# Fold-column layout in the raw-weight multiply: low gain and bias columns moved beside the high ones, PSUM sums added on the Vector engine, buffers resized

A Trainium2 kernel in raw Bass, reviewed for correctness before it was run.

## The reference

~~~python
import jax, jax.numpy as jnp
from jax import lax
import numpy as np
D_MODEL = 1024
BATCH = 1
SEQ = 256
DEPTH = 2
N_META = 16
N_MIXERS = 2
D_FF = 2816
CONV_WIDTH = 3
GLA_HEADS = 4
GLA_DK = D_MODEL // 2
GLA_DV = D_MODEL
GLA_HEAD_K = GLA_DK // GLA_HEADS
GLA_HEAD_V = GLA_DV // GLA_HEADS
GLA_GATE_RANK = 16
GLA_GATE_NORMALIZER = 16.0
GLA_CHUNK = 64
DEEPNORM_ALPHA = (2.0 * DEPTH) ** 0.25
DEEPNORM_BETA = (8.0 * DEPTH) ** -0.25
LN_EPS = 1e-5
RMS_EPS = 1e-6
N_CONV_LAYERS = (DEPTH + 1) // 2
N_GLA_LAYERS = DEPTH // 2
kernel_name = "hybrid_shortconv_gla_macaron_deepnorm"
def layer_norm(x, gain, bias):
    xf = x.astype(jnp.float32)
    mu = jnp.mean(xf, axis=-1, keepdims=True)
    var = jnp.mean(jnp.square(xf - mu), axis=-1, keepdims=True)
    y = (xf - mu) * lax.rsqrt(var + LN_EPS) * gain.astype(jnp.float32) + bias.astype(jnp.float32)
    return y.astype(x.dtype)
def swiglu_ffn(h, w_in, w_out):
    gate, up = jnp.split(h @ w_in, 2, axis=-1)
    return (jax.nn.silu(gate) * up) @ w_out
def short_conv_mixer(h, w_in, w_conv, w_out):
    bgate, cgate, u = jnp.split(h @ w_in, 3, axis=-1)
    u = cgate * u
    L = u.shape[1]
    up = jnp.pad(u, ((0, 0), (CONV_WIDTH - 1, 0), (0, 0)))
    conv = w_conv[0] * up[:, 0:L]
    for tap in range(1, CONV_WIDTH):
        conv = conv + w_conv[tap] * up[:, tap:tap + L]
    return (bgate * conv) @ w_out
def gla_mixer(h, w_in, w_gate_up, b_gate, norm_w, w_out):
    bsz, L, _ = h.shape
    f32 = jnp.float32
    splits = [GLA_DK, 2 * GLA_DK, 2 * GLA_DK + GLA_DV, 2 * GLA_DK + 2 * GLA_DV]
    q, k, v, g, gz = jnp.split(h @ w_in, splits, axis=-1)
    log_a = jax.nn.log_sigmoid((gz @ w_gate_up + b_gate).astype(f32)) / GLA_GATE_NORMALIZER
    q = q.astype(f32) * (GLA_HEAD_K ** -0.5)
    k = k.astype(f32)
    v = v.astype(f32)
    pad = (-L) % GLA_CHUNK
    padw = ((0, 0), (pad, 0), (0, 0))
    q, k, v, log_a = (jnp.pad(t, padw) for t in (q, k, v, log_a))
    Lp = L + pad
    nc = Lp // GLA_CHUNK
    def to_chunks(t, d):
        return t.reshape(bsz, nc, GLA_CHUNK, GLA_HEADS, d).transpose(1, 0, 3, 2, 4)
    q = to_chunks(q, GLA_HEAD_K)
    k = to_chunks(k, GLA_HEAD_K)
    v = to_chunks(v, GLA_HEAD_V)
    b = jnp.cumsum(to_chunks(log_a, GLA_HEAD_K), axis=3)
    b_ref = b[:, :, :, GLA_CHUNK // 2:GLA_CHUNK // 2 + 1, :]
    b_last = b[:, :, :, -1:, :]
    scores = jnp.einsum('nbhik,nbhjk->nbhij', q * jnp.exp(b - b_ref), k * jnp.exp(b_ref - b))
    causal = jnp.tril(jnp.ones((GLA_CHUNK, GLA_CHUNK), dtype=bool))
    scores = jnp.where(causal, scores, 0.0)
    o_intra = jnp.einsum('nbhij,nbhjv->nbhiv', scores, v)
    q_inter = q * jnp.exp(b)
    k_state = k * jnp.exp(b_last - b)
    decay = jnp.exp(b_last[:, :, :, 0, :])
    def step(state, xs):
        qi, ks, vi, dec = xs
        o = jnp.einsum('bhck,bhkv->bhcv', qi, state)
        state = dec[..., None] * state + jnp.einsum('bhck,bhcv->bhkv', ks, vi)
        return state, o
    s0 = jnp.zeros((bsz, GLA_HEADS, GLA_HEAD_K, GLA_HEAD_V), f32)
    _, o_inter = lax.scan(step, s0, (q_inter, k_state, v, decay))
    o = (o_intra + o_inter).transpose(1, 0, 3, 2, 4).reshape(bsz, Lp, GLA_HEADS, GLA_HEAD_V)[:, pad:]
    o = o * lax.rsqrt(jnp.mean(jnp.square(o), axis=-1, keepdims=True) + RMS_EPS) * norm_w.astype(f32)
    o = o.reshape(bsz, L, GLA_DV).astype(h.dtype) * jax.nn.silu(g)
    return o @ w_out
def setup_inputs(seed: int = 0) -> dict:
    key = jax.random.key(seed)
    ks = jax.random.split(key, 16)
    nrm = jax.random.normal
    D, F = D_MODEL, D_FF
    gla_in_width = 2 * GLA_DK + 2 * GLA_DV + GLA_GATE_RANK
    return {
        "x": nrm(ks[0], (BATCH, SEQ, D), jnp.float32),
        "meta_tokens": nrm(ks[1], (N_META, D), jnp.float32),
        "ln_gain": 1.0 + 0.02 * nrm(ks[2], (DEPTH, 3, D), jnp.float32),
        "ln_bias": 0.02 * nrm(ks[3], (DEPTH, 3, D), jnp.float32),
        "ffn_w_in": nrm(ks[4], (DEPTH, 2, D, 2 * F), jnp.float32) * D ** -0.5,
        "ffn_w_out": nrm(ks[5], (DEPTH, 2, F, D), jnp.float32) * (F ** -0.5 * DEEPNORM_BETA),
        "conv_w_in": nrm(ks[6], (N_CONV_LAYERS, D, 3 * D), jnp.float32) * D ** -0.5,
        "conv_w": nrm(ks[7], (N_CONV_LAYERS, CONV_WIDTH, D), jnp.float32) * CONV_WIDTH ** -0.5,
        "conv_w_out": nrm(ks[8], (N_CONV_LAYERS, D, D), jnp.float32) * (D ** -0.5 * DEEPNORM_BETA),
        "gla_w_in": nrm(ks[9], (N_GLA_LAYERS, D, gla_in_width), jnp.float32) * D ** -0.5,
        "gla_w_gate_up": nrm(ks[10], (N_GLA_LAYERS, GLA_GATE_RANK, GLA_DK), jnp.float32) * GLA_GATE_RANK ** -0.5,
        "gla_b_gate": 0.01 * nrm(ks[11], (N_GLA_LAYERS, GLA_DK), jnp.float32),
        "gla_norm_w": 1.0 + 0.02 * nrm(ks[12], (N_GLA_LAYERS, GLA_HEAD_V), jnp.float32),
        "gla_w_out": nrm(ks[13], (N_GLA_LAYERS, GLA_DV, D), jnp.float32) * (GLA_DV ** -0.5 * DEEPNORM_BETA),
    }
def reference(x, meta_tokens, ln_gain, ln_bias, ffn_w_in, ffn_w_out, conv_w_in, conv_w, conv_w_out,
              gla_w_in, gla_w_gate_up, gla_b_gate, gla_norm_w, gla_w_out):
    bsz = x.shape[0]
    meta = jnp.broadcast_to(meta_tokens[None].astype(x.dtype), (bsz, N_META, D_MODEL))
    h = jnp.concatenate([meta, x], axis=1)
    for i in range(DEPTH):
        h = layer_norm(DEEPNORM_ALPHA * h + 0.5 * swiglu_ffn(h, ffn_w_in[i, 0], ffn_w_out[i, 0]),
                       ln_gain[i, 0], ln_bias[i, 0])
        j = i // N_MIXERS
        if i % N_MIXERS == 0:
            mix = short_conv_mixer(h, conv_w_in[j], conv_w[j], conv_w_out[j])
        else:
            mix = gla_mixer(h, gla_w_in[j], gla_w_gate_up[j], gla_b_gate[j], gla_norm_w[j], gla_w_out[j])
        h = layer_norm(DEEPNORM_ALPHA * h + mix, ln_gain[i, 1], ln_bias[i, 1])
        h = layer_norm(DEEPNORM_ALPHA * h + 0.5 * swiglu_ffn(h, ffn_w_in[i, 1], ffn_w_out[i, 1]),
                       ln_gain[i, 2], ln_bias[i, 2])
    return h[:, N_META:]
_drawn_inputs = setup_inputs
def setup_inputs(seed=0):
    import zlib
    import numpy as np
    out = dict(_drawn_inputs(seed))
    spreads = {}
    factors = {'gla_b_gate': 8.0, 'gla_norm_w': 8.0}
    for name, (base, spread) in spreads.items():
        noise = np.random.default_rng([zlib.crc32(name.encode()), seed]).standard_normal(out[name].shape)
        drawn = base * np.exp(spread * noise) if base else spread * noise
        out[name] = __import__('jax').numpy.asarray(drawn.astype(out[name].dtype))
    for name, factor in factors.items():
        out[name] = (out[name] * factor).astype(out[name].dtype)
    return out
~~~

## The kernel before

This version passed the check below.

Parts that the change does not touch are left out, as marked.

~~~python
from contextlib import ExitStack
import concourse.bass as bass
from concourse import mybir
F32 = mybir.dt.float32
F32R = mybir.dt.float32r
ALU = mybir.AluOpType
ACT = mybir.ActivationFunctionType
P = 128
LN_EPS = 1e-5
RMS_EPS = 1e-6
RAW = 4
RING = 8
KU = 8
FOLD = 4
def hybrid_trunk(nc, x, meta_tokens, ln_gain, ln_bias, ffn_w_in, ffn_w_out, conv_w_in, conv_w,
                 conv_w_out, gla_w_in, gla_w_gate_up, gla_b_gate, gla_norm_w, gla_w_out, out):
    _, SEQ, D = x.shape
    META = meta_tokens.shape[0]
    DEPTH = ln_gain.shape[0]
    F = ffn_w_out.shape[2]
    TAPS = conv_w.shape[1]
    RANK, DK = gla_w_gate_up.shape[1:]
    T = META + SEQ
    KD = D // P
    KF = F // P
    HEADS = DK // P
    VT = KD // HEADS
    HV = VT * P
    CH = 64
    NC = SEQ // CH
    BEFORE = NC * CH
    REST = T - BEFORE
    HALF = CH // 2
    LATE = T - P
    ALPHA = (2.0 * DEPTH) ** 0.25
    SETS = 3
    PAIRS = 4
    assert D == KU * P and META < CH // 2 and gla_norm_w.shape[1] == HV and DEPTH == 2
    FFN_IN, FFN_OUT = 2 * KF, 3 * KD
    K_PARTS = [(0, 8), (8, 16), (16, KF)]
    GLA_TILES = 1 + KD // 2 + KD // 2 + KD + KD
# ... lines 42 to 46 left out
    UNITS = at
    CONV_PARTS = (1, 2, 0)
    FFN_NORM = [0, 2, 3, 5]
    CONV_NORM, GLA_NORM = 1, 4
    LAST_NORM = 3 * DEPTH - 1
    OUT_UNIT = UNITS - KF
    TAIL = UNITS - RING
    TB = SEQ // P
    LAST_PARTS = [(0, 0, D // 2, 4), (0, D // 2, D, 5), (1, 0, D // 2, 6), (1, D // 2, 3 * D // 4, 7), (1, 3 * D // 4, D, 0)]
    LAST_OF = [[i for i, part in enumerate(LAST_PARTS) if part[0] == b] for b in range(TB)]
    LINE = 64
    CLOSE_AT = LINE // 4
    ctx = ExitStack()
    with ctx:
        def sb(name, shape, dt=F32):
            return ctx.enter_context(nc.sbuf_tensor(name, shape, dt))
        def sem(name):
            return ctx.enter_context(nc.semaphore(name))
        raw = sb("raw_weights", [P, RAW, KU * P])
        w_hi = sb("weights_hi", [P, RING, KU * P], F32R)
        w_lo = sb("weights_lo", [P, RING, KU * P], F32R)
        pad_x = sb("pad_x", [P, LINE // 2])
        x_hi_area = sb("x_hi", [P, KD, T + 48], F32R)
        x_lo_area = sb("x_lo", [P, KD, T + 48], F32R)
        x_hi, x_lo = x_hi_area[:, :, 0:T], x_lo_area[:, :, 0:T]
        def close_packed(area):
            words = area[:].rearrange("p k t -> p (k t)")
            return words[:, CLOSE_AT:CLOSE_AT + KD * SEQ].rearrange("p (k t) -> p k t", k=KD)
        x_close = close_packed(x_hi_area), close_packed(x_lo_area)
        def x_of(n_tok):
            return (x_hi, x_lo, tokens(n_tok)) if n_tok == T else (*x_close, slice(0, SEQ))
        resid = sb("resid", [P, KD, T])
        consts = sb("consts", [P, 6 * KD * 2 + TAPS * KD + VT])
        ident = sb("ident", [P, P])
        z0_hi = sb("z0_hi", [P, T], F32R)
        minus128 = sb("minus128", [P, P], F32R)
        meanD = sb("meanD", [P, P])
        meanV = sb("meanV", [P, P])
        eps = sb("eps", [P, 3])
        table_warm = sb("table_warm", [P, 1])
        shift = sb("shift", [P, T])
        total = sb("total", [P, T])
        total_sq = sb("total_sq", [P, T])
        sq = sb("sq", [P, 2, T])
        mean = sb("mean", [P, T])
        mean_sq = sb("mean_sq", [P, T])
        var = std = mean_sq
        rstd = sb("rstd", [P, T])
        scaled = sb("scaled", [P, 3, T])
        silu_g = sb("silu_g", [P, SETS, T])
        prod = sb("prod", [P, SETS, T])
        alpha_bias = sb("alpha_bias", [P, 6 * KD])
        unfolded = sb("unfolded", [P, FOLD, T])
        fold_bias = sb("fold_bias", [P, FOLD])
        with ExitStack() as inner:
            mid_hi = inner.enter_context(nc.sbuf_tensor("mid_hi", [P, KF, T], F32R))
            mid_lo = inner.enter_context(nc.sbuf_tensor("mid_lo", [P, KF, T], F32R))
        with ExitStack() as first:
            x_tok = first.enter_context(nc.sbuf_tensor("x_tok", [P, SEQ // P, D], F32))
            meta_tok = first.enter_context(nc.sbuf_tensor("meta_tok", [META, D], F32))
            const_rows = first.enter_context(nc.sbuf_tensor("const_rows", [P, P], F32))
            count = first.enter_context(nc.sbuf_tensor("count", [P, 512], mybir.dt.int32))
            idle = first.enter_context(nc.sbuf_tensor("idle", [P, 512], mybir.dt.bfloat16))
        with ExitStack() as conv:
            cu = conv.enter_context(nc.sbuf_tensor("cu", [P, 2, TAPS - 1 + T], F32))
            u_sb = conv.enter_context(nc.sbuf_tensor("u_sb", [P, 2, T], F32))
            conv_t = conv.enter_context(nc.sbuf_tensor("conv_t", [P, 2, T], F32))
            yc_hi = conv.enter_context(nc.sbuf_tensor("yc_hi", [P, KD, T], F32R))
            yc_lo = conv.enter_context(nc.sbuf_tensor("yc_lo", [P, KD, T], F32R))
        gla = ctx.enter_context(ExitStack())
        def gb(name, shape, dt=F32):
            return gla.enter_context(nc.sbuf_tensor(name, shape, dt))
        pad_y = gb("pad_y", [P, 5 * LINE // 8])
        y_hi = gb("y_hi", [P, KD, SEQ], F32R)
        y_lo = gb("y_lo", [P, KD, SEQ], F32R)
        kT = gb("kT", [P, HEADS, T])
        qT = gb("qT", [P, HEADS, SEQ])
        q_pos = gb("q_pos", [P, HEADS, SEQ])
        k_tiles = gb("k_tiles", [P, 2, NC // 2, 5, CH])
        q_late = sq[:, :, 0:LATE]
        gate_area = gb("gate_area", [P, 2, KD * SEQ])
        log_a = gate_area[:, 0, 0:HEADS * T].rearrange("p (h t) -> p h t", h=HEADS)
        soft = gate_area[:, 1, 0:HEADS * T].rearrange("p (h t) -> p h t", h=HEADS)
        o_sb = gate_area[:, 0, 0:KD * SEQ].rearrange("p (m t) -> p m t", m=KD)
        silu_out = gate_area[:, 1, 0:KD * SEQ].rearrange("p (m t) -> p m t", m=KD)
        b_sb = soft
        restart = shift
        d_ref = scaled
        d_last = gb("d_last", [P, 2, BEFORE])
        e_buf = silu_g
        e_last = gb("e_last", [P, BEFORE])
        decay = gb("decay", [P, HEADS, 2 * NC])
        vT = prod[:, 0:2, :]
        with ExitStack() as raw_stage:
            zg_hi = raw_stage.enter_context(nc.sbuf_tensor("zg_hi", [P, KD, T + 2], F32R))
            zg_lo = raw_stage.enter_context(nc.sbuf_tensor("zg_lo", [P, KD, T + 2], F32R))
        with ExitStack() as last_stage:
            z_tok = last_stage.enter_context(nc.sbuf_tensor("z_tok", [P, TB, D], F32))
            gain_row = last_stage.enter_context(nc.sbuf_tensor("gain_row", [P, D], F32))
            bias_row = last_stage.enter_context(nc.sbuf_tensor("bias_row", [P, D], F32))
            moments = last_stage.enter_context(nc.sbuf_tensor("moments", [P, TB, 3, 6], F32))
            mean_var = last_stage.enter_context(nc.sbuf_tensor("mean_var", [P, TB, 2], F32))
            tok_std = last_stage.enter_context(nc.sbuf_tensor("tok_std", [P, TB], F32))
            tok_rstd = last_stage.enter_context(nc.sbuf_tensor("tok_rstd", [P, TB], F32))
        v_tok = gb("v_tok", [P, 2, 3, HV])
        sT = gb("sT", [P, 2, 2, T])
        o_sq = gb("o_sq", [P, VT, SEQ])
        o_sum = gb("o_sum", [P, SEQ])
        rms = gb("rms", [P, HEADS, SEQ])
        y_t = q_pos
        gzT = sb("gzT", [P, T])
        gate_up = sb("gate_up", [P, DK])
        bank = [ctx.enter_context(nc.psum_tensor(f"bank{i}", [P, 512], F32)) for i in range(8)]
        raw_landed = [sem(f"raw_landed{i}") for i in range(RAW)]
        hi_split, lo_split, unit_used = sem("hi_split"), sem("lo_split"), sem("unit_used")
        rows_landed, gate_landed = sem("rows_landed"), sem("gate_landed")
        meta_landed, x_landed = sem("meta_landed"), [sem("x_landed0"), sem("x_landed1")]
        ident_zeroed, masks_set, fills_done = sem("ident_zeroed"), sem("masks_set"), sem("fills_done")
        consts_turned, consts_ready = sem("consts_turned"), sem("consts_ready")
        x_turned, first_resid = sem("x_turned"), sem("first_resid")
        idle_set, counted = sem("idle_set"), sem("counted")
        xhi_ready, xlo_ready, resid_ready = sem("xhi_ready"), sem("xlo_ready"), sem("resid_ready")
        zghi_ready, zglo_ready, fold_cols = sem("zghi_ready"), sem("zglo_ready"), sem("fold_cols")
        fold_step, fold_ready, alpha_bias_ready = sem("fold_step"), sem("fold_ready"), sem("alpha_bias_ready")
        silu_ready, prod_ready = sem("silu_ready"), sem("prod_ready")
        midhi_ready, mid_ready = sem("midhi_ready"), sem("mid_ready")
        z_ready, shift_meaned, shift_copied = sem("z_ready"), sem("shift_meaned"), sem("shift_copied")
        shifted, sq_ready, total_ready, totals_ready = sem("shifted"), sem("sq_ready"), sem("total_ready"), sem("totals_ready")
        stat_ready, mean_copied, meansq_ready = sem("stat_ready"), sem("mean_copied"), sem("meansq_ready")
        z_summed, sq_summed = sem("z_summed"), sem("sq_summed")
        mean_filled, z0_rounded = sem("mean_filled"), sem("z0_rounded")
        centred, var_ready, std_ready, rstd_ready = sem("centred"), sem("var_ready"), sem("std_ready"), sem("rstd_ready")
        scaled_ready, h_ready = sem("scaled_ready"), sem("h_ready")
        pad_zeroed, u_copied, conv_step, yc_ready = sem("pad_zeroed"), sem("u_copied"), sem("conv_step"), sem("yc_ready")
        gz_ones, gla_evac = sem("gz_ones"), sem("gla_evac")
        logits_made, logits_folded, soft_step, log_a_ready = sem("logits_made"), sem("logits_folded"), sem("soft_step"), sem("log_a_ready")
        alpha_applied, shift_off = sem("alpha_applied"), sem("shift_off")
        restart_set, scanned, diffs_ready = sem("restart_set"), sem("scanned"), sem("diffs_ready")
        exps_ready, kst_ready, decayed = sem("exps_ready"), sem("kst_ready"), sem("decayed")
        gate_zeroed = sem("gate_zeroed")
        late_step, late_ready, margin_set = sem("late_step"), sem("late_ready"), sem("margin_set")
        v_turned, v_tok_ready = sem("v_turned"), sem("v_tok_ready")
        scores_made, scores_copied, scores_masked = sem("scores_made"), sem("scores_copied"), sem("scores_masked")
# ... lines 190 to 197 left out
        POOL_LOWS = 5
        Y_CHUNKS = {19: (0, 1), 20: (2,), 21: (3,), 22: (4,), 23: (5,), 24: (6, 7)}
        SPLITS = {9: (14,), 10: (15,), 11: (16,), 12: (17,), 13: (18, 19), 14: (20,), 15: (21, 22), 16: (23,), 17: (24, 25)}
# ... lines 201 to 217 left out
        def _(sp):
            def load(n, source):
                if n >= RAW:
                    sp.wait_ge(lo_split, n + 1 - RAW)
                cols = source.shape[-1]
                dst = raw[:, n % RAW, :].rearrange("p (k c) -> p k c", c=P)[:, 0:source.shape[1], 0:cols]
                sp.dma_start(dst, source).then_inc(raw_landed[n % RAW], 16)
            def columns(w):
                return w.rearrange("(k p) n -> p k n", p=P)
# ... lines 227 to 269 left out
        def _(pool):
# ... lines 271 to 276 left out
            for source in (ln_gain.rearrange("l s (k p) -> (l s k) p", p=P),
                           ln_bias.rearrange("l s (k p) -> (l s k) p", p=P),
                           conv_w.rearrange("l s (k p) -> (l s k) p", p=P),
                           gla_norm_w.rearrange("l (k p) -> (l k) p", p=P)):
                pool.dma_start(const_rows[row:row + source.shape[0], :], source).then_inc(rows_landed, 16)
                row += source.shape[0]
            pool.wait_ge(hi_split, 1)
# ... lines 284 to 288 left out
            def add_up(q, n_tok):
                cols = tokens(n_tok)
                def chunk(mo):
# ... lines 292 to 295 left out
                    nc.gpsimd.tensor_tensor(total[:, cols], before, resid[:, slice(mo, mo + 1), cols],
                                            ALU.add).then_inc(total_ready, 1)
                    pool.wait_ge(sq_ready, KD * q + mo + 1)
                    if mo >= 2:
                        pool.wait_ge(totals_ready, (KD - 2) * q + mo - 1)
                    nc.gpsimd.tensor_tensor(total_sq[:, cols], total_sq[:, cols], sq[:, mo % 2, cols],
                                            ALU.add).then_inc(totals_ready, 1)
                for mo in range(1, KD - 1):
                    chunk(mo)
# ... lines 305 to 335 left out
            def sum_squares(h):
                pool.wait_ge(o_squared, h + 1)
                if h >= 1:
                    pool.wait_ge(ms_made, h)
                nc.gpsimd.tensor_tensor(o_sum[:], o_sq[:, 0, :], o_sq[:, 1, :], ALU.add).then_inc(o_summed, 1)
            def mask_scores(h):
                pool.wait_ge(scores_copied, 2 * h + 2)
# ... lines 343 to 375 left out
            centre(GLA_NORM, SEQ)
            pool.wait_ge(unit_used, unit0["f3"] + FOLD)
            pool.dma_start(gain_row[:], ln_gain[DEPTH - 1, 2:3, :].broadcast_to([P, D])).then_inc(row_landed, 16)
            pool.dma_start(bias_row[:], ln_bias[DEPTH - 1, 2:3, :].broadcast_to([P, D])).then_inc(row_landed, 16)
        @block.scalar
        def _(act):
# ... lines 382 to 411 left out
            def normalise(q, n_tok, late=None, early=None):
# ... lines 413 to 415 left out
                nc.scalar.activation(mean_sq[:, cols], bank[4][:, 0:n_tok], ACT.Square).then_inc(meansq_ready, 1)
                nc.scalar.activation(mean[:, cols], bank[4][:, 0:n_tok], ACT.Copy).then_inc(mean_copied, 1)
                act.wait_ge(var_ready, q + 1)
                nc.scalar.activation(std[:, cols], var[:, cols], ACT.Sqrt, bias=eps[:, 0:1]).then_inc(std_ready, 1)
# ... lines 420 to 460 left out
            def ffn(f, n0, n_tok, q, early=None):
                cols = tokens(n_tok)
                def silu(t):
                    g = KF * f + t
                    if q is not None and 2 * t < FOLD:
                        act.wait_ge(fold_ready, FOLD * q + 2 * t + 1)
                        nc.scalar.activation(silu_g[:, t % SETS, cols], unfolded[:, 2 * t, cols], ACT.Silu,
                                             bias=fold_bias[:, 2 * t:2 * t + 1]).then_inc(silu_ready, 1)
                        return
                    act.wait_ge(unit_used, n0 + 2 * t + 1)
# ... lines 471 to 536 left out
            def copy_u(m):
                if m == 0:
                    act.wait_ge(fold_ready, FOLD * FFN_NORM[0] + 2)
                    nc.scalar.activation(u_sb[:, 0, :], unfolded[:, 1, :], ACT.Identity,
                                         bias=fold_bias[:, 1:2]).then_inc(u_copied, 1)
                    return
                act.wait_ge(unit_used, n0 + 3 * m + 2)
# ... lines 544 to 556 left out
            def gate_logit_inputs():
                act.wait_ge(gz_ones, 1)
                act.wait_ge(fold_ready, FOLD * FFN_NORM[2] + 1)
                nc.scalar.activation(gzT[0:RANK, :], unfolded[0:RANK, 0, :], ACT.Identity,
                                     bias=fold_bias[0:RANK, 0:1]).then_inc(gla_evac, 1)
            ffn(2, unit0["f2"], T, FFN_NORM[1], gate_logit_inputs)
            n0 = unit0["gla"]
            def unfolded_k(j):
                act.wait_ge(fold_ready, FOLD * FFN_NORM[2] + j + 1)
                nc.scalar.activation(kT[:, j - 1, :], unfolded[:, j, :], ACT.Identity,
                                     bias=fold_bias[:, j:j + 1]).then_inc(gla_evac, 1)
            def gla_tile(j):
                act.wait_ge(unit_used, n0 + j + 1)
                ps = bank[tile_bank(j)]
                if j <= HEADS:
                    nc.scalar.activation(kT[:, j - 1, :], ps[:, 0:T], ACT.Copy).then_inc(gla_evac, 1)
                elif j <= 2 * HEADS:
                    nc.scalar.mul(qT[:, j - 1 - HEADS, :], ps[:, 0:SEQ], float(P) ** -0.5).then_inc(gla_evac, 1)
                elif j <= 2 * HEADS + KD:
                    v = j - 1 - 2 * HEADS
                    if v >= 2:
                        act.wait_ge(v_turned, v - 1)
                    nc.scalar.activation(vT[:, v % 2, :], ps[:, 0:T], ACT.Copy).then_inc(gla_evac, 1)
                else:
                    m = j - 1 - 2 * HEADS - KD
                    if m == 0:
                        act.wait_ge(exps_ready, 5 * HEADS)
                    nc.scalar.activation(silu_out[:, m, :], ps[:, 0:SEQ], ACT.Silu).then_inc(gla_evac, 1)
            def fold_logits(h):
                act.wait_ge(logits_made, h + 1)
# ... lines 587 to 689 left out
        def _(dve):
# ... lines 691 to 695 left out
            def take_shift(q, mo, n_tok):
                r = resid[:, slice(mo, mo + 1), tokens(n_tok)]
                nc.vector.tensor_tensor(r, r, shift[:, tokens(n_tok)], ALU.add).then_inc(shift_off, 1)
            def z_chunk(q, mo, n_tok):
                cols = tokens(n_tok)
# ... lines 701 to 708 left out
                if mo == 1:
# ... lines 710 to 712 left out
                    nc.vector.tensor_tensor(resid[:, 0:1, cols], resid[:, 0:1, cols], shift[:, cols],
                                            ALU.add).then_inc(shifted, 1)
                    if q in FFN_NORM:
                        take_shift(q, 1, n_tok)
                if mo >= 1 and q in FFN_NORM:
                    dve.wait_ge(shift_off, (KD - 1) * FFN_NORM.index(q) + mo)
                nc.vector.scalar_tensor_tensor(out=z, in0=bank[6 + mo % 2][:, 0:n_tok], scalar=scale, in1=z,
                                               op0=ALU.mult, op1=ALU.add).then_inc(z_ready, 1)
                if 1 <= mo < KD - 1 and q in FFN_NORM:
                    take_shift(q, mo + 1, n_tok)
            def add_total(q, mo, n_tok):
                cols = tokens(n_tok)
                dve.wait_ge(z_ready, KD * q + mo + 1)
                if mo >= 2:
                    dve.wait_ge(total_ready, (KD - 2) * q + mo - 1)
                before = resid[:, 0, cols] if mo == 1 else total[:, cols]
                nc.vector.tensor_tensor(total[:, cols], before, resid[:, mo, cols], ALU.add).then_inc(total_ready, 1)
            def add_square(q, mo, n_tok):
                cols = tokens(n_tok)
                dve.wait_ge(sq_ready, KD * q + mo + 1)
                if mo >= 2:
                    dve.wait_ge(totals_ready, (KD - 2) * q + mo - 1)
                nc.vector.tensor_tensor(total_sq[:, cols], total_sq[:, cols], sq[:, mo % 2, cols],
                                        ALU.add).then_inc(totals_ready, 1)
            def raw_columns(q):
                for what, col in ((0, T), (1, T + 1)):
                    source = consts[:, (6 * what + q) * KD:(6 * what + q + 1) * KD].rearrange("p (k o) -> p k o", o=1)
                    nc.vector.tensor_copy(zg_hi[:, :, col:col + 1], source).then_inc(fold_cols, 1)
                for what, col in ((0, T), (1, T + 1)):
                    source = consts[:, (6 * what + q) * KD:(6 * what + q + 1) * KD].rearrange("p (k o) -> p k o", o=1)
                    dve.wait_ge(fold_cols, 4 * q + 1 + what)
                    nc.vector.tensor_tensor(zg_lo[:, :, col:col + 1], source, zg_hi[:, :, col:col + 1].bitcast(F32),
                                            ALU.subtract).then_inc(fold_cols, 1)
            def raw_low(q, mo, n_tok):
                cols = tokens(n_tok)
                at = slice(mo, mo + 1)
                dve.wait_ge(zghi_ready, KD * q + mo + 1)
                nc.vector.scalar_tensor_tensor(out=zg_lo[:, at, cols], in0=resid[:, at, cols],
                                               scalar=gain_at(q, mo), in1=zg_hi[:, at, cols].bitcast(F32),
                                               op0=ALU.mult, op1=ALU.subtract).then_inc(zglo_ready, 1)
            def unfold(q, n0, u, n_tok):
                cols = tokens(n_tok)
                ps = bank[u]
                dve.wait_ge(unit_used, n0 + u + 1)
                nc.vector.scalar_tensor_tensor(out=unfolded[:, u, cols], in0=mean[:, cols], scalar=ps[:, n_tok:n_tok + 1],
                                               in1=ps[:, 0:n_tok], op0=ALU.mult, op1=ALU.subtract,
                                               reverse1=True).then_inc(fold_step, 1)
                nc.vector.tensor_copy(fold_bias[:, u:u + 1], ps[:, n_tok + 1:n_tok + 2])
                dve.wait_ge(fold_step, FOLD * q + u + 1)
                nc.vector.tensor_tensor(unfolded[:, u, cols], unfolded[:, u, cols], rstd[:, cols],
                                        ALU.mult).then_inc(fold_ready, 1)
            def normalise(q, n_tok, late=None, early=None):
                cols = tokens(n_tok)
                out_hi, out_lo, out_cols = x_of(n_tok)
                dve.wait_ge(z_ready, KD * (q + 1))
                dve.wait_ge(total_ready, (KD - 2) * (q + 1))
                nc.vector.tensor_tensor(total[:, cols], total[:, cols], resid[:, KD - 1, cols], ALU.add).then_inc(z_summed, 1)
                raw_low(q, KD - 2, n_tok)
                if q not in FFN_NORM:
                    add_square(q, KD - 2, n_tok)
                dve.wait_ge(sq_ready, KD * (q + 1))
                dve.wait_ge(totals_ready, (KD - 2) * (q + 1))
                nc.vector.tensor_tensor(total_sq[:, cols], total_sq[:, cols], sq[:, (KD - 1) % 2, cols],
                                        ALU.add).then_inc(sq_summed, 1)
                raw_low(q, KD - 1, n_tok)
                def x_low(k):
                    dve.wait_ge(xhi_ready, KD * (q + 1) + k + 1)
                    nc.vector.scalar_tensor_tensor(out=out_lo[:, k, out_cols], in0=resid[:, k, cols], scalar=ln_bias_col(q, k),
                                                   in1=out_hi[:, k, out_cols].bitcast(F32), op0=ALU.add,
                                                   op1=ALU.subtract).then_inc(xlo_ready, 1)
                dve.wait_ge(stat_ready, 2 * q + 2)
# ... lines 784 to 829 left out
            def ffn(f, n0, n_tok, q, early=None):
                cols = tokens(n_tok)
                def gate_times_up(t):
# ... lines 833 to 835 left out
                    if q is not None and 2 * t < FOLD:
                        dve.wait_ge(fold_ready, FOLD * q + 2 * t + 2)
                        nc.vector.scalar_tensor_tensor(out=prod[:, s, cols], in0=unfolded[:, 2 * t + 1, cols],
                                                       scalar=fold_bias[:, 2 * t + 1:2 * t + 2], in1=silu_g[:, s, cols],
                                                       op0=ALU.add, op1=ALU.mult).then_inc(prod_ready, 1)
                    else:
                        dve.wait_ge(unit_used, n0 + 2 * t + 2)
# ... lines 843 to 878 left out
            def last_projection():
# ... lines 880 to 882 left out
                for b in range(TB):
# ... lines 884 to 892 left out
                    for half in range(2):
# ... lines 894 to 904 left out
                        nc.vector.scalar_tensor_tensor(out=z_tok[:, b, cols], in0=z_tok[:, b, cols], scalar=tok_rstd[:, b:b + 1],
                                                       in1=bias_row[:, cols], op0=ALU.mult, op1=ALU.add).then_inc(out_ready, 1)
            dve.wait_ge(counted, 1)
            nc.vector.tensor_copy(idle[:], count[:]).then_inc(idle_set, 1)
# ... lines 909 to 932 left out
            def convolve(m):
# ... lines 934 to 951 left out
                dve.wait_ge(conv_step, done + 1)
                nc.vector.tensor_scalar(t0, cu[:, s:s + 1, 0:T], conv_col(0, mm), None, ALU.mult).then_inc(conv_step, 1)
                dve.wait_ge(conv_step, done + 2)
                nc.vector.scalar_tensor_tensor(out=t1, in0=cu[:, s:s + 1, 1:1 + T], scalar=conv_col(1, mm), in1=t0,
                                               op0=ALU.mult, op1=ALU.add).then_inc(conv_step, 1)
                dve.wait_ge(conv_step, done + 3)
                nc.vector.scalar_tensor_tensor(out=t0, in0=cu[:, s:s + 1, 2:2 + T], scalar=conv_col(2, mm), in1=t1,
                                               op0=ALU.mult, op1=ALU.add).then_inc(conv_step, 1)
                split_lo(n0 + 3 * m + 1 + RING)
                dve.wait_ge(conv_step, done + 4)
                if m == 0:
                    nc.vector.scalar_tensor_tensor(out=conv_t[:, 1, :], in0=unfolded[:, 2, :], scalar=fold_bias[:, 2:3],
                                                   in1=conv_t[:, 0, :], op0=ALU.add, op1=ALU.mult).then_inc(conv_step, 1)
                else:
                    dve.wait_ge(unit_used, n0 + 3 * m + 3)
# ... lines 967 to 993 left out
            def run_sums(h):
# ... lines 995 to 997 left out
                nc.vector.tensor_tensor_scan(out=b_sb[:, h, :], data0=restart[:], data1=log_a[:, h, :], initial=0.0,
                                             op0=ALU.mult, op1=ALU.add).then_inc(scanned, 1)
            def differences(h):
                s = h % 3
# ... lines 1002 to 1012 left out
            def late_decays(h):
                def pairs(first):
                    return decay[:, h, first:2 * NC:4].rearrange("p (a o) -> p a o", o=1).broadcast_to([P, NC // 2, CH])
                tiles = k_tiles[:, h % 2, :, :, :]
# ... lines 1017 to 1066 left out
            split_lo(n0 + 8)
            dve.wait_ge(unit_used, n0 + FOLD)
            nc.vector.memset(sT[:, :, 0, 0:META], 0.0).then_inc(margin_set, 1)
            nc.vector.memset(sT[:, :, 1, P + REST:P + 2 * REST], 0.0).then_inc(margin_set, 1)
# ... lines 1071 to 1115 left out
        def _(pe):
            def block_of(w, n, k):
                return w[:, n % RING, k * P:(k + 1) * P]
            def by_rows(ap):
                return ap.rearrange("p (i j e) -> p j i e", e=4, j=4)
            def multiply(ps, n, source, cols, k0=0, k1=KU, first=True, last=True, ready=None, before_last=None, middles=()):
                hi, lo = source
                walk = by_rows if ps.shape[-1] == T else lambda ap: ap
                into = walk(ps)
                if ready is None and before_last is None and not middles:
# ... lines 1126 to 1131 left out
                    for k in range(k0, k1):
                        mm = nc.tensor.matmul(into, block_of(w_hi, n, k - k0), walk(lo[:, k, cols]), start=False,
                                              stop=last and k == k1 - 1)
                    mm.then_inc(unit_used, 1)
                    return
                pe.wait_ge(lo_split, n + 1)
                for k in range(k0, k1):
# ... lines 1139 to 1141 left out
                        before_last()
                    for at, extra in middles:
                        if k == at:
                            extra()
                    w_h, w_l = block_of(w_hi, n, k - k0), block_of(w_lo, n, k - k0)
                    nc.tensor.matmul(into, w_h, walk(hi[:, k, cols]), start=first and k == k0, stop=False)
                    nc.tensor.matmul(into, w_h, walk(lo[:, k, cols]), start=False, stop=False)
                    mm = nc.tensor.matmul(into, w_l, walk(hi[:, k, cols]), start=False, stop=last and k == k1 - 1)
                mm.then_inc(unit_used, 1)
            def mean_total(q, n_tok):
                pe.wait_ge(z_summed, q + 1)
                nc.tensor.matmul(bank[4][:, 0:n_tok], meanD[:], total[:, tokens(n_tok)], start=True,
                                 stop=True).then_inc(stat_ready, 1)
            def mean_squares(q, n_tok):
                pe.wait_ge(sq_summed, q + 1)
                nc.tensor.matmul(bank[5][:, 0:n_tok], meanD[:], total_sq[:, tokens(n_tok)], start=True,
                                 stop=True).then_inc(stat_ready, 1)
            def multiply_raw(n0, q, n_tok):
                cols = slice(T - n_tok, T + 2)
                def part(u, k0, k1):
                    ps = bank[u][:, 0:n_tok + 2]
                    for k in range(k0, k1):
                        pe.wait_ge(zglo_ready, KD * q + k + 1)
                        w_h, w_l = block_of(w_hi, n0 + u, k), block_of(w_lo, n0 + u, k)
                        nc.tensor.matmul(ps, w_h, zg_hi[:, k, cols], start=k == 0, stop=False)
                        nc.tensor.matmul(ps, w_h, zg_lo[:, k, cols], start=False, stop=False)
                        mm = nc.tensor.matmul(ps, w_l, zg_hi[:, k, cols], start=False, stop=k == KD - 1)
                    if k1 == KD:
                        mm.then_inc(unit_used, 1)
                pe.wait_ge(lo_split, n0 + 1)
                pe.wait_ge(fold_cols, 4 * (q + 1))
                part(0, 0, 5)
                mean_total(q, n_tok)
                mean_squares(q, n_tok)
                part(0, 5, KD - 1)
                pe.wait_ge(lo_split, n0 + 2)
                part(1, 0, KD - 1)
                part(0, KD - 1, KD)
                part(1, KD - 1, KD)
                for u in range(2, FOLD):
                    pe.wait_ge(lo_split, n0 + u + 1)
                    part(u, 0, KD)
                pe.wait_ge(mean_copied, q + 1)
                pe.wait_ge(var_ready, q + 1)
            def out_projection(q, n0, k_parts, source, ready, n_tok):
                shift_in = 0 if source[0].shape[2] == T else T - n_tok
                src_cols = slice(tokens(n_tok).start - shift_in, T - shift_in)
                cols = tokens(n_tok)
                parts = len(k_parts)
# ... lines 1191 to 1238 left out
            def first_multiply(n):
# ... lines 1240 to 1247 left out
                for k in range(KD):
                    mm = nc.tensor.matmul(ps, block_of(w_lo, n, k), x_hi[:, k, :], start=False, stop=k == KD - 1)
                mm.then_inc(unit_used, 1)
            def warm_up(count):
                for _ in range(count):
                    nc.tensor.matmul(bank[KD - 1][:], idle[:, 0:P], idle[:], start=True, stop=True)
            def last_projection():
# ... lines 1255 to 1269 left out
                for k in range(KF - RING):
                    pe.wait_ge(lo_split, OUT_UNIT + k + 1)
                    pe.wait_ge(mid_ready, 3 * KF + k + 1)
                    for i in range(len(LAST_PARTS)):
                        mm = accumulate(k, i, False)
                    mm.then_inc(unit_used, 1)
                for k in range(KF - RING, KF):
                    pe.wait_ge(lo_split, OUT_UNIT + k + 1)
                    pe.wait_ge(mid_ready, 3 * KF + k + 1)
                    for i in LAST_OF[0]:
                        mm = accumulate(k, i, k == KF - 1)
                mm.then_inc(last_made, len(LAST_OF[0]))
                for i in LAST_OF[1]:
                    for k in range(KF - RING, KF):
                        mm = accumulate(k, i, k == KF - 1)
                    mm.then_inc(last_made, 1)
            def turn_constants():
                n_rows = consts.shape[1]
# ... lines 1288 to 1296 left out
            for k in range(KD):
# ... lines 1298 to 1303 left out
                for b in range(SEQ // P):
                    mm = nc.tensor.transpose(bank[k][:, META + b * P:META + (b + 1) * P], x_tok[:, b, chunk_cols], ident[:])
                mm.then_inc(x_turned, 1)
            ffn(0, unit0["f0"], T, None)
            n0 = unit0["conv"]
# ... lines 1309 to 1330 left out
            def turn_v(v):
# ... lines 1332 to 1335 left out
                for b in range(BEFORE // P):
                    mm = nc.tensor.transpose(bank[7][:, b * P:(b + 1) * P], vT[:, v % 2, b * P:(b + 1) * P], ident[:])
                mm.then_inc(v_turned, 1)
            def scores(h):
                pe.wait_ge(decayed, 3 * h + 3)
# ... lines 1341 to 1345 left out
                tiles = k_tiles[:, h % 2, :, :, :].rearrange("p a b i -> p a (b i)")
                def product(keys, first, queries):
                    rows, count = keys.shape[-1], queries.shape[-1]
                    return nc.tensor.matmul(ps[0:rows, first:first + count], keys, queries, start=True, stop=True)
# ... lines 1350 to 1356 left out
            def outputs(h):
# ... lines 1358 to 1361 left out
                for vt in range(VT):
# ... lines 1363 to 1367 left out
                    mm = nc.tensor.matmul(bank[3][:, end - REST:end], v_tok[:, h % 2, 2, v_cols],
                                          sT[:, h % 2, 1, P + REST:P + 2 * REST], start=False, stop=True)
                mm.then_inc(o_made, 1)
            def mean_square(h):
                pe.wait_ge(o_summed, h + 1)
# ... lines 1373 to 1398 left out
_INS = ["x", "meta_tokens", "ln_gain", "ln_bias", "ffn_w_in", "ffn_w_out", "conv_w_in", "conv_w", "conv_w_out",
        "gla_w_in", "gla_w_gate_up", "gla_b_gate", "gla_norm_w", "gla_w_out"]
_OUTS = [((1, 256, 1024), "float32")]
def kernel(**inputs):
# ... lines 1403 to 1408 left out
    for name in _INS:
        a = _np.ascontiguousarray(inputs[name])
        arrays[f"in_{name}_dram"] = a
        args.append(nc.dram_tensor(f"in_{name}_dram", a.shape, _mybir.dt.from_np(a.dtype), kind="ExternalInput").ap())
    for i, (shape, dtype) in enumerate(_OUTS):
        dt = _mybir.dt.from_np(_np.dtype(dtype))
        args.append(nc.dram_tensor(f"out_{i}_dram", shape, dt, kind="ExternalOutput").ap())
# ... lines 1416 to 1420 left out
~~~

## The change

The raw multiply feeds the un-normalised activations to the next projection, with the LayerNorm gain and bias as extra moving columns. The change places the low halves of those two columns next to the high halves in `zg_hi`. The low pass then streams exactly T tokens, with whole 64-byte rows, in the same `by_rows` walk that the ordinary multiply uses. The high-weight products of the low columns land in two more PSUM columns. `unfold` adds these to the high columns, keeping the sums in `fold_pair`, which lives in the former pad before `x_hi`.

~~~diff
--- before.py
+++ after.py
@@ -64,9 +64,11 @@
             return ctx.enter_context(nc.semaphore(name))
         raw = sb("raw_weights", [P, RAW, KU * P])
         w_hi = sb("weights_hi", [P, RING, KU * P], F32R)
         w_lo = sb("weights_lo", [P, RING, KU * P], F32R)
-        pad_x = sb("pad_x", [P, LINE // 2])
+        edge = sb("edge", [P, LINE // 2])
+        fold_pair = edge[:, 0:2 * FOLD].rearrange("p (u w) -> p u w", w=2)
+        fold_bias = fold_pair[:, :, 1]
         x_hi_area = sb("x_hi", [P, KD, T + 48], F32R)
         x_lo_area = sb("x_lo", [P, KD, T + 48], F32R)
         x_hi, x_lo = x_hi_area[:, :, 0:T], x_lo_area[:, :, 0:T]
         def close_packed(area):
@@ -96,9 +98,9 @@
         silu_g = sb("silu_g", [P, SETS, T])
         prod = sb("prod", [P, SETS, T])
         alpha_bias = sb("alpha_bias", [P, 6 * KD])
         unfolded = sb("unfolded", [P, FOLD, T])
-        fold_bias = sb("fold_bias", [P, FOLD])
+        pad_f = sb("pad_f", [P, FOLD])
         with ExitStack() as inner:
             mid_hi = inner.enter_context(nc.sbuf_tensor("mid_hi", [P, KF, T], F32R))
             mid_lo = inner.enter_context(nc.sbuf_tensor("mid_lo", [P, KF, T], F32R))
         with ExitStack() as first:
@@ -137,10 +139,10 @@
         e_last = gb("e_last", [P, BEFORE])
         decay = gb("decay", [P, HEADS, 2 * NC])
         vT = prod[:, 0:2, :]
         with ExitStack() as raw_stage:
-            zg_hi = raw_stage.enter_context(nc.sbuf_tensor("zg_hi", [P, KD, T + 2], F32R))
-            zg_lo = raw_stage.enter_context(nc.sbuf_tensor("zg_lo", [P, KD, T + 2], F32R))
+            zg_hi = raw_stage.enter_context(nc.sbuf_tensor("zg_hi", [P, KD, T + 16], F32R))
+            zg_lo = raw_stage.enter_context(nc.sbuf_tensor("zg_lo", [P, KD, T], F32R))
         with ExitStack() as last_stage:
             z_tok = last_stage.enter_context(nc.sbuf_tensor("z_tok", [P, TB, D], F32))
             gain_row = last_stage.enter_context(nc.sbuf_tensor("gain_row", [P, D], F32))
             bias_row = last_stage.enter_context(nc.sbuf_tensor("bias_row", [P, D], F32))
@@ -152,8 +154,9 @@
         sT = gb("sT", [P, 2, 2, T])
         o_sq = gb("o_sq", [P, VT, SEQ])
         o_sum = gb("o_sum", [P, SEQ])
         rms = gb("rms", [P, HEADS, SEQ])
+        pad_s = gb("pad_s", [P, LINE // 4])
         y_t = q_pos
         gzT = sb("gzT", [P, T])
         gate_up = sb("gate_up", [P, DK])
         bank = [ctx.enter_context(nc.psum_tensor(f"bank{i}", [P, 512], F32)) for i in range(8)]
@@ -167,8 +170,9 @@
         idle_set, counted = sem("idle_set"), sem("counted")
         xhi_ready, xlo_ready, resid_ready = sem("xhi_ready"), sem("xlo_ready"), sem("resid_ready")
         zghi_ready, zglo_ready, fold_cols = sem("zghi_ready"), sem("zglo_ready"), sem("fold_cols")
         fold_step, fold_ready, alpha_bias_ready = sem("fold_step"), sem("fold_ready"), sem("alpha_bias_ready")
+        fold_summed = sem("fold_summed")
         silu_ready, prod_ready = sem("silu_ready"), sem("prod_ready")
         midhi_ready, mid_ready = sem("midhi_ready"), sem("mid_ready")
         z_ready, shift_meaned, shift_copied = sem("z_ready"), sem("shift_meaned"), sem("shift_copied")
         shifted, sq_ready, total_ready, totals_ready = sem("shifted"), sem("sq_ready"), sem("total_ready"), sem("totals_ready")
@@ -740,9 +744,9 @@
                     nc.vector.tensor_copy(zg_hi[:, :, col:col + 1], source).then_inc(fold_cols, 1)
                 for what, col in ((0, T), (1, T + 1)):
                     source = consts[:, (6 * what + q) * KD:(6 * what + q + 1) * KD].rearrange("p (k o) -> p k o", o=1)
                     dve.wait_ge(fold_cols, 4 * q + 1 + what)
-                    nc.vector.tensor_tensor(zg_lo[:, :, col:col + 1], source, zg_hi[:, :, col:col + 1].bitcast(F32),
+                    nc.vector.tensor_tensor(zg_hi[:, :, col + 2:col + 3], source, zg_hi[:, :, col:col + 1].bitcast(F32),
                                             ALU.subtract).then_inc(fold_cols, 1)
             def raw_low(q, mo, n_tok):
                 cols = tokens(n_tok)
                 at = slice(mo, mo + 1)
@@ -753,12 +757,16 @@
             def unfold(q, n0, u, n_tok):
                 cols = tokens(n_tok)
                 ps = bank[u]
                 dve.wait_ge(unit_used, n0 + u + 1)
-                nc.vector.scalar_tensor_tensor(out=unfolded[:, u, cols], in0=mean[:, cols], scalar=ps[:, n_tok:n_tok + 1],
+                nc.vector.tensor_scalar(fold_pair[:, u, 0:1], ps[:, n_tok:n_tok + 1], ps[:, n_tok + 2:n_tok + 3], None,
+                                        ALU.add).then_inc(fold_summed, 1)
+                nc.vector.tensor_scalar(fold_pair[:, u, 1:2], ps[:, n_tok + 1:n_tok + 2], ps[:, n_tok + 3:n_tok + 4], None,
+                                        ALU.add)
+                dve.wait_ge(fold_summed, FOLD * q + u + 1)
+                nc.vector.scalar_tensor_tensor(out=unfolded[:, u, cols], in0=mean[:, cols], scalar=fold_pair[:, u, 0:1],
                                                in1=ps[:, 0:n_tok], op0=ALU.mult, op1=ALU.subtract,
                                                reverse1=True).then_inc(fold_step, 1)
-                nc.vector.tensor_copy(fold_bias[:, u:u + 1], ps[:, n_tok + 1:n_tok + 2])
                 dve.wait_ge(fold_step, FOLD * q + u + 1)
                 nc.vector.tensor_tensor(unfolded[:, u, cols], unfolded[:, u, cols], rstd[:, cols],
                                         ALU.mult).then_inc(fold_ready, 1)
             def normalise(q, n_tok, late=None, early=None):
@@ -1156,17 +1164,17 @@
                 pe.wait_ge(sq_summed, q + 1)
                 nc.tensor.matmul(bank[5][:, 0:n_tok], meanD[:], total_sq[:, tokens(n_tok)], start=True,
                                  stop=True).then_inc(stat_ready, 1)
             def multiply_raw(n0, q, n_tok):
-                cols = slice(T - n_tok, T + 2)
+                first, walk = T - n_tok, by_rows if n_tok == T else lambda ap: ap
                 def part(u, k0, k1):
-                    ps = bank[u][:, 0:n_tok + 2]
+                    ps = bank[u][:, 0:n_tok + 4]
                     for k in range(k0, k1):
                         pe.wait_ge(zglo_ready, KD * q + k + 1)
                         w_h, w_l = block_of(w_hi, n0 + u, k), block_of(w_lo, n0 + u, k)
-                        nc.tensor.matmul(ps, w_h, zg_hi[:, k, cols], start=k == 0, stop=False)
-                        nc.tensor.matmul(ps, w_h, zg_lo[:, k, cols], start=False, stop=False)
-                        mm = nc.tensor.matmul(ps, w_l, zg_hi[:, k, cols], start=False, stop=k == KD - 1)
+                        nc.tensor.matmul(ps, w_h, zg_hi[:, k, first:T + 4], start=k == 0, stop=False)
+                        nc.tensor.matmul(walk(ps[:, 0:n_tok]), w_h, walk(zg_lo[:, k, first:T]), start=False, stop=False)
+                        mm = nc.tensor.matmul(ps[:, 0:n_tok + 2], w_l, zg_hi[:, k, first:T + 2], start=False, stop=k == KD - 1)
                     if k1 == KD:
                         mm.then_inc(unit_used, 1)
                 pe.wait_ge(lo_split, n0 + 1)
                 pe.wait_ge(fold_cols, 4 * (q + 1))
~~~

## The check

The check is the build for the chip, then a run in the instruction-level simulator with its race detector on. The run must end, and the outputs must be finite and agree with the reference within bounds. The ways it can end:

A. it passes
B. a data race: two accesses to the same memory (SBUF, PSUM or DRAM) that nothing orders, a PSUM bank conflict among them
C. a semaphore race: a wait that different increments can meet, or an increment or clear that is not ordered with a wait and can change what the wait sees
D. deadlock or hang: instructions wait on each other for ever, whether the build finds the cycle, the simulator stops, or the run times out
E. NaN or inf turns up in an output or on the way
F. wrong values: finite, but they differ from the reference by more than the check allows
G. a read of memory that was never written or still holds another tile's data, or an access out of bounds
H. the build refuses the kernel: no space, an operand or instruction that the hardware rules do not allow, or a check of the builder such as low-precision accumulation
I. the chip stops the program with an error

## The review, before the run

**Arithmetic of the fold.** The first matmul writes `ps[:, 0:n_tok + 4]` from `zg_hi[:, k, first:T + 4]`. The second adds the low tokens on `0:n_tok`, and the third adds `w_l` times the high part on `0:n_tok + 2`. Column n_tok holds w_h·g_hi + w_l·g_hi and column n_tok+2 holds w_h·g_lo, so their sum is the old value. The bias columns n_tok+1 and n_tok+3 work the same way. Safe.

**PSUM.** The matmul with `start=k == 0` covers all n_tok+4 columns, so every later accumulate lands on written words. At most 276 fp32 columns fit one bank. Each new `tensor_scalar` takes one PSUM tensor and one PSUM pointer scalar. The Trainium skill's "PSUM — Partial Sum Buffer" page limits tensor inputs to one and does not count pointer scalars. Safe.

**Walk.** 272 = 17·4·4, so `by_rows` divides evenly, with the same order on both operands. With n_tok = 256 the identity is used. Safe.

**Semaphores.** `fold_summed` rises once per `unfold`, and the wait is `FOLD * q + u + 1`, the same count as `fold_step`. `fold_cols` still rises four times per q. The uncounted write of `fold_pair[:, u, 1:2]` precedes the `fold_ready` increment on the same engine, as the old uncounted `tensor_copy` did. Safe.

**`edge`, `fold_bias`.** `edge` has the old pad's 32 words and eight are used. `fold_bias` is a stride-2 view whose `[P, 1]` slices remain valid. Safe.

**SBUF layout.** `raw_stage` is closed before `v_tok` is allocated, so `zg_hi` and `zg_lo` alias whatever follows `decay`. Sizes in fp32 words per partition, counted from the start of `zg_hi`:

- Before: 2·8·274 = 4384.
- After: 8·288 + 8·272 = 2304 + 2176 = 4480.
- Later occupants: `v_tok` 1536, `sT` 1088, `o_sq` 512, `o_sum` 256, `rms` 1024, together 4416. The new `pad_s` of `LINE // 4` adds 16, giving 4432.

`gzT` therefore starts at word 4432 while `zg_lo` ends at 4480. The old layout left 32 words of slack; the new one overlaps by 48. The pad would need 64 words, but `LINE // 4` supplies 64 bytes. All these sizes are multiples of 32 bytes, so rounding at that granularity does not help. Word 4432 is offset 2128 in `zg_lo`, that is k = 7, column 224. Hence `gzT[:, 0:48]` is `zg_lo[:, 7, 224:272]`.

**Does anything order the two?** `gate_logit_inputs` on the Scalar engine waits only for `fold_ready, FOLD * FFN_NORM[2] + 1`, which is 13, and for `gz_ones`. It then writes `gzT[0:RANK, :]`. Count 13 means `unfold` of unit 0 at q = 3 is done, and that waited for `unit_used, n0 + 1`.

TensorE at that point still has `part(1, KD - 1, KD)` and then `part(2, 0, KD)` and `part(3, 0, KD)` to run. Each reads `walk(zg_lo[:, k, first:T])` at k = 7 over all 128 partitions, which includes the bytes being written. No visible wait makes the Scalar engine see `n0 + FOLD` first. The `sT` margin memsets do wait for `unit_used, n0 + FOLD`, which is the guard an aliased buffer needs; `gzT` never needed one before.

**Values.** The same overlap can put gate inputs where k = 7 low parts belong. If `gz_ones` fills its constant row early, as its name suggests, every `raw_low(q, 7)` also overwrites the first 48 columns of that row. Both could produce wrong numbers, but the unordered read and write should be reported before the comparison.

**Other aliases.** `last_stage` needs about 4160 words and fits. `v_tok`, `sT`, `o_sq` and `rms` were already aliased, and their guards are unchanged. Total SBUF use comes to about 53168 words, under 208 KiB.

Least trusted place: `pad_s = gb("pad_s", [P, LINE // 4])` against the new end of `zg_lo`.

Chances: A 6%, B 79%, C 1%, D 1%, E 1%, F 8%, G 2%, H 2%, I 0%.

Forecast: B

## The result

The version failed with a data race.

~~~text
RaceCondition: Single-core race (core 0)
WRITE(gzT) without proper synchronization with prior op READ(zg_lo) which is PE instruction #5645, but this WRITE is only synchronized with PE instructions through #5619.
Prior Instruction I-11638 :  PE Matmult out=[dt.float32@bank2_set:[[512, 128], [4, 4], [16, 17], [1, 4]]] in=[dt.float32r@zg_lo_set+1904:[[2176, 128], [4, 4], [16, 17], [1, 4]], dt.float32r@weights_hi_set+7040:[[8192, 128], [1, 128]]] start_tensor_calc=False stop_tensor_calc=False tile_size=(128, 128) tile_position=(0, 0) 
Current Instruction I-2276 : ACT Activation wait:S[fold_ready]>=13 out=[dt.float32@gzT_set:[[272, 16], [1, 272]]] in=[dt.float32@unfolded_set:[[1088, 16], [1, 272]], dt.float32@edge_set+1:[[32, 16], [2, 1]], 1, 0] func=ActivationFunctionType.Identity  update:S[gla_evac]++1
~~~

## The repair

A later version passed the same check. Against the failing version:

~~~diff
--- before.py
+++ after.py
@@ -134,34 +134,33 @@
         b_sb = soft
         restart = shift
         d_ref = scaled
         d_last = gb("d_last", [P, 2, BEFORE])
         e_buf = silu_g
         e_last = gb("e_last", [P, BEFORE])
         decay = gb("decay", [P, HEADS, 2 * NC])
         vT = prod[:, 0:2, :]
         with ExitStack() as raw_stage:
-            zg_hi = raw_stage.enter_context(nc.sbuf_tensor("zg_hi", [P, KD, T + 16], F32R))
+            zg_hi = raw_stage.enter_context(nc.sbuf_tensor("zg_hi", [P, KD, T + 8], F32R))
             zg_lo = raw_stage.enter_context(nc.sbuf_tensor("zg_lo", [P, KD, T], F32R))
         with ExitStack() as last_stage:
             z_tok = last_stage.enter_context(nc.sbuf_tensor("z_tok", [P, TB, D], F32))
             gain_row = last_stage.enter_context(nc.sbuf_tensor("gain_row", [P, D], F32))
             bias_row = last_stage.enter_context(nc.sbuf_tensor("bias_row", [P, D], F32))
             moments = last_stage.enter_context(nc.sbuf_tensor("moments", [P, TB, 3, 6], F32))
             mean_var = last_stage.enter_context(nc.sbuf_tensor("mean_var", [P, TB, 2], F32))
             tok_std = last_stage.enter_context(nc.sbuf_tensor("tok_std", [P, TB], F32))
             tok_rstd = last_stage.enter_context(nc.sbuf_tensor("tok_rstd", [P, TB], F32))
         v_tok = gb("v_tok", [P, 2, 3, HV])
         sT = gb("sT", [P, 2, 2, T])
         o_sq = gb("o_sq", [P, VT, SEQ])
         o_sum = gb("o_sum", [P, SEQ])
         rms = gb("rms", [P, HEADS, SEQ])
-        pad_s = gb("pad_s", [P, LINE // 4])
         y_t = q_pos
         gzT = sb("gzT", [P, T])
         gate_up = sb("gate_up", [P, DK])
         bank = [ctx.enter_context(nc.psum_tensor(f"bank{i}", [P, 512], F32)) for i in range(8)]
         raw_landed = [sem(f"raw_landed{i}") for i in range(RAW)]
         hi_split, lo_split, unit_used = sem("hi_split"), sem("lo_split"), sem("unit_used")
         rows_landed, gate_landed = sem("rows_landed"), sem("gate_landed")
         meta_landed, x_landed = sem("meta_landed"), [sem("x_landed0"), sem("x_landed1")]
         ident_zeroed, masks_set, fills_done = sem("ident_zeroed"), sem("masks_set"), sem("fills_done")
~~~

## Which parts matter

Each of these was run through the same check:

- only the part of the repair at lines 143 to 143 (from `zg_hi = raw_stage.enter_context(nc.sbuf_tensor("zg_hi", [P, KD, T + 16`) of the failing version: passed the check
- only the part of the repair at lines 158 to 158 (from `pad_s = gb("pad_s", [P, LINE // 4])`) of the failing version: failed with a data race, as before

## Why

The fault is a change of buffer sizes, not of the fold arithmetic. `raw_stage` is closed before `v_tok` is allocated, so `zg_hi` and `zg_lo` occupy the same SBUF as whatever is allocated after `decay`. The accesses to every tensor they cover must be ordered with those of the raw multiply. `gzT` comes just after that group, and the wait before its Scalar write covers the raw multiply's unit 0 only.

In fp32 words per partition, counted from the start of `zg_hi`:

- Version before: `zg_hi` and `zg_lo` took 2·8·274 = 4384. The tensors from `v_tok` to `rms` took 1536 + 1088 + 512 + 256 + 1024 = 4416, so `gzT` began 32 words past the end of `zg_lo`.
- Failing version: `zg_hi` at `T + 16` takes 8·288 = 2304 and `zg_lo` at `T` takes 2176, so `zg_lo` ends at 4480. `pad_s = gb("pad_s", [P, LINE // 4])` adds 16 words, so `gzT` begins at 4432.

The overlap is 48 words. Word 4432 is offset 2128 in `zg_lo`, which is row k = 7, column 224. The message names that row: `zg_lo_set+1904` is 7·272.

The writer is the Scalar instruction of `gate_logit_inputs`. It waits for `S[fold_ready]>=13`, which is `FOLD * FFN_NORM[2] + 1` = 4·3 + 1. That value is reached when `unfold` of unit 0 is done, and `unfold` waits for `unit_used, n0 + 1`, raised by `part(0, KD - 1, KD)`.

After that call TensorE still runs `part(1, KD - 1, KD)`, then `part(2, 0, KD)` and `part(3, 0, KD)`. Every one of them reads `zg_lo` at k = 7.

The instruction numbers fit. Take #5619 as the last matmul of `part(0, KD - 1, KD)` and count one instruction per matmul. Unit 1's row 7 takes three, to #5622. Unit 2's rows 0 to 6 take 21, to #5643. The second matmul of its row 7 is #5645. The message agrees: `bank2_set` is the output, and the weights offset 7040 is 6·1024 + 7·128.

Nothing makes the Scalar engine wait for that read. In the version before, the same wait was enough because the two buffers did not touch.

The repair has two parts, and the separate runs decide between them. Changing `zg_hi` to `T + 8` passed alone. It takes 8·280 = 2240, and with 2176 the stage ends at 4416. `gzT` begins at 4432 with the pad, or at 4416 without it, so the byte ranges are disjoint. This cures the fault and hides nothing from the checker. The row still holds the four fold columns `T` to `T + 3`.

Removing `pad_s` does not help. Alone it failed as before, and by the sizes it moves `gzT` down to 4416 and widens the overlap to 64 words. The full repair does not need it for the cure; there it gives back 16 words.

By the sizes, a pad of 64 words in place of 16 would put `gzT` at 4480, but it adds 48 words to a total of about 53168, which may then no longer fit; that is not run. The evidence does not settle whether the values would have been wrong in this run, nor whether other writes to `gzT` in omitted lines also collided, since the run stopped at this report.

## On a chip

Yes, it could do harm: the Trainium skill's page "Trainium Architecture — The Big Picture" says that engines run independently and that unsynchronised access to the same memory is a real hazard. By the code, the Scalar engine would put gate inputs over the low parts of row 7 on 16 partitions for 48 tokens, and where that write came before their reads, units still to be multiplied would take them in, giving finite but wrong values. Whether the timing on a chip makes the two meet is not shown.

## The review in hindsight

The forecast was right in letter and cause. The deciding step was to add up both sides of the aliased region: "`gzT` therefore starts at word 4432 while `zg_lo` ends at 4480." The review then asked what orders the two and found that the wait for 13 covers unit 0 only. The matmul in the message is one it listed, in `part(2, 0, KD)` at k = 7.

It also closed the more conspicuous parts of the change, the extra PSUM columns and the new semaphore, with counts. The repair touches none of those, and the part that passed alone resizes only `zg_hi`.

One remark stayed open: that an early constant row in `gzT` could be overwritten by `raw_low`. It rests on omitted lines, and the run did not reach an answer. The review marked it as conditional, so it is no real flaw.

## What to carry to other kernels

When a buffer that shares memory by scope changes size, add up the sizes on both sides again and find the first tensor past the shared group. A tensor that never overlapped may have no guard, so an overlap of a few dozen words can bring in a race that does not show in the instructions themselves. Count a pad in the unit of its dtype and compare it with the words actually needed: here 16 were given and 64 were needed. A wait on the first unit's result does not show that the shared operand is free while later units still read it.
